# A change to a kernel

A Trainium2 kernel in Tile. Each change is traced through the code before it is run; then its result is given, and at the end why.

## The inputs

From the reference program:

~~~python
D_MODEL = 2048
BATCH = 1
SEQ = 256
DEPTH = 1
ATTN_WIDTH = D_MODEL // 2
ATTN_HEAD_DIM = 128
ATTN_HEADS = ATTN_WIDTH // ATTN_HEAD_DIM
DILATED_BRANCHES = ((128, 1), (512, 4), (2048, 16))
ROPE_THETA = 500000.0
ROPE_DIM = ATTN_HEAD_DIM // 4
HG_WIDTH = D_MODEL - ATTN_WIDTH
HG_EXPAND = 128
HG_HEADS = HG_WIDTH // HG_EXPAND
HG_CHUNK = 64
MIX_WIDTH = ATTN_WIDTH + HG_WIDTH
IN_COLS = 3 * ATTN_WIDTH + 4 * HG_WIDTH
D_FF = 4 * D_MODEL
N_MOD = 6
EPS = 1e-6
N_MIXERS = 3
SB_HEADS = 16
SB_HEAD_DIM = D_MODEL // SB_HEADS
SB_WIDTH = SB_HEADS * SB_HEAD_DIM
Q_BLOCK = 128
GM_CHUNK = 128
GM_GROUPS = 16
GM_WIDTH = D_MODEL
GM_GROUP_DIM = GM_WIDTH // GM_GROUPS
SSD_INNER = 2 * D_MODEL
SSD_HEAD_DIM = 64
SSD_HEADS = SSD_INNER // SSD_HEAD_DIM
SSD_GROUPS = 8
SSD_HPG = SSD_HEADS // SSD_GROUPS
SSD_STATE = 128
SSD_CONV = 4
SSD_CHUNK = 128
SSD_CONV_DIM = SSD_INNER + 2 * SSD_GROUPS * SSD_STATE
SSD_PROJ = SSD_INNER + SSD_CONV_DIM + SSD_HEADS
def setup_inputs(seed=0):
    out = dict(first_inputs(seed))
    for name, value in second_inputs(seed + 1).items():
        if name != "x":
            out[name + "_2"] = value
    return out
def setup_inputs(seed=0):
    import zlib
    import numpy as np
    out = dict(_drawn_inputs(seed))
    spreads = {}
    factors = {'norm1_w': 4.108,
     'q_norm_w': 8.0,
     'k_norm_w': 8.0,
     'attn_out_norm_w': 4.353,
     'hg_lb_logits': 6.899,
     'hg_norm_w': 6.569,
     'norm_mix_g_2': 4.396,
     'norm_mlp_g_2': 3.654,
     'sb_q_norm_g_2': 8.0,
     'sb_k_norm_g_2': 8.0}
    for name, (base, spread) in spreads.items():
        noise = np.random.default_rng([zlib.crc32(name.encode()), seed]).standard_normal(out[name].shape)
        drawn = base * np.exp(spread * noise) if base else spread * noise
        out[name] = __import__('jax').numpy.asarray(drawn.astype(out[name].dtype))
    for name, factor in factors.items():
        out[name] = (out[name] * factor).astype(out[name].dtype)
    return out
~~~

## The kernel

This version passes the check below. Parts that the changes do not touch are left out, as marked.

~~~python
import math
from contextlib import ExitStack
import numpy as np
import concourse.bass as bass
import concourse.tile as tile
from concourse import mybir
from concourse._compat import with_exitstack
F32 = mybir.dt.float32
F32R = mybir.dt.float32r
I32 = mybir.dt.int32
U8 = mybir.dt.uint8
AF = mybir.ActivationFunctionType
ALU = mybir.AluOpType
AX = mybir.AxisListType
P = 128
T = 256
D = 2048
NK = D // P
DH = 128
EPS = 1e-6
NEG = -1.0e30
KC = 2
C_N1, C_N2, C_MIX, C_MLP, C_C, C_AO, C_LB = 0, 16, 32, 48, 64, 80, 88
C_Q, C_K, C_HG, C_SQ, C_SK = 104, 105, 106, 107, 108
# ... lines 25 to 30 left out
def kernel_body(ctx: ExitStack, tc: tile.TileContext, I: dict, out: bass.AP, dbg=None):
    nc = tc.nc
    V, S, G, TE = nc.vector, nc.scalar, nc.gpsimd, nc.tensor
    cp = ctx.enter_context(tc.tile_pool(name="cp", bufs=1))
    xp = ctx.enter_context(tc.tile_pool(name="xp", bufs=1))
    wp = ctx.enter_context(tc.tile_pool(name="wp", bufs=5))
# ... lines 37 to 39 left out
    psA = ctx.enter_context(tc.tile_pool(name="psA", bufs=4, space=bass.MemoryType.PSUM))
    psB = ctx.enter_context(tc.tile_pool(name="psB", bufs=4, space=bass.MemoryType.PSUM))
    def big():
        return tp.tile([P, 1024], F32, tag="w", name="w")
    def bank():
        return psB.tile([P, 512], F32, tag="ps", name="ps")
    def small(n, dt=F32):
        return sp.tile([P, n], dt, tag=f"s{n}", name=f"s{n}")
# ... lines 48 to 51 left out
    def tap(name, t):
        if dbg is not None and name in dbg:
            nc.sync.dma_start(out=dbg[name], in_=t)
    x = xp.tile([P, 2, D], F32, name="x")
    for t in range(2):
        nc.sync.dma_start(out=x[:, t, :], in_=I["x"][0, t * P : (t + 1) * P, :])
    ident = const("ident", [P, P])
    rows = big()[:, 0:P]
    for at, n, src in (
        (C_N1, 16, I["norm1_w"]), (C_N2, 16, I["norm2_w"]), (C_MIX, 16, I["norm_mix_g_2"]),
        (C_MLP, 16, I["norm_mlp_g_2"]), (C_C, 16, I["c"]), (C_AO, 8, I["attn_out_norm_w"]),
        (C_LB, 16, I["hg_lb_logits"]), (C_Q, 1, I["q_norm_w"]), (C_K, 1, I["k_norm_w"]), (C_HG, 1, I["hg_norm_w"]),
        (C_SQ, 1, I["sb_q_norm_g_2"]), (C_SK, 1, I["sb_k_norm_g_2"]),
    ):
        nc.sync.dma_start(out=rows[at : at + n, :], in_=src.rearrange("a (k p) -> (a k) p", p=P))
    ones = cp.tile([P, P], F32, name="ones")
    V.memset(ones, 1.0)
    cols = cp.tile([P, C_ALL], F32, name="cols")
    ps = bank()
    TE.transpose(ps[:, :C_ALL], rows[:C_ALL, :], ident[:C_ALL, :C_ALL])
    V.tensor_copy(cols, ps[:, :C_ALL])
    def col(at, k):
        return cols[:, at + k : at + k + 1]
    def logexp(after=None):
# ... lines 76 to 80 left out
    csil = cp.tile([P, NK], F32, name="csil")
    logexp()
    ctmp = small(NK)
    S.activation(ctmp, cols[:, C_C : C_C + NK], AF.Exp, scale=-1.0)
    V.tensor_scalar(ctmp, ctmp, 1.0, None, ALU.add)
    V.reciprocal(ctmp, ctmp)
    V.tensor_tensor(csil, cols[:, C_C : C_C + NK], ctmp, ALU.mult)
    def ada_steps(sec, done):
        acc = ap.tile([P, D], F32, tag="ada", name="ada")
        G.memset(acc, 0.0)
        nc.sync.dma_start(out=acc[0:1, :], in_=I["b_ada"][0:1, sec * D : (sec + 1) * D])
        for k in range(NK):
            for h in range(2):
                w = wp.tile([P, 1024], F32, tag="raw", name="raw", bufs=4)
                nc.sync.dma_start(
                    out=w,
                    in_=I["w_ada"][0, k * P : (k + 1) * P, sec * D + h * 1024 : sec * D + (h + 1) * 1024],
                )
                a = acc[:, h * 1024 : (h + 1) * 1024]
                V.scalar_tensor_tensor(a, w, csil[:, k : k + 1], a, ALU.mult, ALU.add)
                yield
        done(acc)
    def ada_sum(acc, p):
        ps = bank()
        TE.matmul(ps, ones, acc[:, p * 512 : (p + 1) * 512], start=True, stop=True)
        return ps
    def row_cols(ps, res):
        t = sp.tile([P, 512], F32, tag="row", name="row", bufs=1)
        S.copy(t[0:1, :], ps[0:1, :])
        f = sp.tile([P, P], F32, tag="junk", name="junk", bufs=2)
        nc.scalar.dma_start(out=f[0:4, :], in_=t[0:1, :].rearrange("a (k p) -> a k p", p=P))
        pt = bank()
        TE.transpose(pt[:, 0:4], f[0:4, :], ident[0:4, 0:4])
        S.copy(res, pt[:, 0:4])
    def ada_cols(acc, res):
        for p in range(4):
            ps = bank()
            TE.matmul(ps[0:1, :], ones[:, 0:1], acc[:, p * 512 : (p + 1) * 512], start=True, stop=True)
            row_cols(ps, res[:, 4 * p : 4 * p + 4])
    def ada_rows(acc):
        for p in range(4):
            ps = ada_sum(acc, p)
            S.copy(acc[:, p * 512 : (p + 1) * 512], ps)
        gates.append(acc)
    gates = []
    mod_scale = cp.tile([P, NK], F32, name="mod_scale")
    mod_shift = cp.tile([P, NK], F32, name="mod_shift")
    mod_a = cp.tile([P, NK], F32, name="mod_a")
    def ada_gain(at, k0=0, k1=NK):
        V.scalar_tensor_tensor(mod_a[:, k0:k1], mod_scale[:, k0:k1], 1.0, cols[:, at + k0 : at + k1],
                               ALU.add, ALU.mult)
    def rsqrt(ss, n, scale):
        m = small(n)
        V.tensor_scalar(m, ss, scale, EPS, ALU.mult, ALU.add)
        y = small(n)
        S.activation(y, m, AF.Ln)
        S.activation(y, y, AF.Exp, scale=-0.5)
        u = small(n)
        V.tensor_tensor(u, y, y, ALU.mult)
# ... lines 140 to 154 stand in the diff
            out=raw, in_=w[r0 : r0 + KC * P, c0 : c0 + 512].rearrange("(j p) n -> p j n", p=P)
        )
        hi = wp.tile([P, KC, 512], F32R, tag="hi", name="hi")
        S.copy(hi, raw)
        lo = wp.tile([P, KC, 512], F32R, tag="lo", name="lo")
        V.tensor_tensor(lo, raw, hi.bitcast(F32), ALU.subtract)
# ... lines 161 to 168 stand in the diff
                    k = k0 + j
                    a, b = xh[:, k, t * P : (t + 1) * P], xl[:, k, t * P : (t + 1) * P]
# ... lines 171 to 180 stand in the diff
                for j in range(KC):
                    k = k0 + j
                    a, b = hi[:, j, m * P : (m + 1) * P], lo[:, j, m * P : (m + 1) * P]
# ... lines 184 to 191 stand in the diff
        for j in range(2):
            p = ps[:, j * T : (j + 1) * T]
            S.activation(yh[:, k + j, :], p, AF.Copy, scale=col(g, k + j))
            V.scalar_tensor_tensor(
                yl[:, k + j, :], p, col(g, k + j), yh[:, k + j, :].bitcast(F32), ALU.mult, ALU.subtract
            )
    def block_transposed(b, src=None):
        if src is None:
            src = [x[:, t, b * 512 : (b + 1) * 512] for t in range(2)]
        for h in range(2):
            ps = bank()
            for j in range(2):
                k = 2 * h + j
                for t in range(2):
                    transposes(ps[:, j * T + t * P : j * T + (t + 1) * P], src[t][:, k * P : (k + 1) * P])
            yield 4 * b + 2 * h, ps
    def block_sumsq(b, ss):
        for t in range(2):
            j = big()
# ... lines 211 to 214 left out
    def row_rsqrt(ss):
        s2 = small(2)
        V.tensor_reduce(s2, ss.rearrange("p (t b) -> p t b", t=2), AX.X, ALU.add)
        return rsqrt(s2, 2, 1.0 / D)
    def block_raw(b, src=None):
        t = big()
        for k, ps in block_transposed(b, src):
            S.copy(t[:, (k % 4) * T : (k % 4 + 2) * T], ps)
        return t
    def norm_full(raws, ss, yh, yl):
        r = row_rsqrt(ss)
        d = big()[:, 0:T]
        ps = bank()
        for t in range(2):
            V.tensor_scalar(d[:, t * P : (t + 1) * P], ident, r[:, t : t + 1], None, ALU.mult)
            TE.matmul(ps[:, t * P : (t + 1) * P], ones, d[:, t * P : (t + 1) * P], start=True, stop=True)
        rb = cp.tile([P, T], F32, tag="rb", name="rb")
        S.copy(rb, ps[:, 0:T])
        return rb
    def norm_apply(raws, rb, yh, yl, ks=range(NK)):
        for k in ks:
            y = raws[k // 4][:, (k % 4) * T : (k % 4 + 1) * T]
            V.scalar_tensor_tensor(y, y, mod_a[:, k : k + 1], rb, ALU.mult, ALU.mult)
            S.activation(yh[:, k, :], y, AF.Identity, bias=mod_shift[:, k : k + 1])
            V.scalar_tensor_tensor(
                yl[:, k, :], y, mod_shift[:, k : k + 1], yh[:, k, :].bitcast(F32), ALU.add, ALU.subtract
            )
    def pair(name):
        return [xp.tile([P, NK, T], F32R, tag=f"{name}{i}", name=f"{name}{i}") for i in range(2)]
    def head_norm(accs, r=None):
        ss = small(8)
        for t in range(2):
            for h in range(4):
                S.activation(sp.tile([P, P], F32, tag="junk", name="junk", bufs=2), accs[t][:, h * DH : (h + 1) * DH], AF.Square,
                             scale=1.0 if r is None else r[:, t : t + 1], accum_out=ss[:, t * 4 + h : t * 4 + h + 1])
        rr = rsqrt(ss, 8, 1.0 / DH)
        if r is not None:
            V.tensor_tensor(rr.rearrange("p (t h) -> p t h", t=2), rr.rearrange("p (t h) -> p t h", t=2),
                            r.unsqueeze(2).to_broadcast([P, 2, 4]), ALU.mult)
        y = big()
        for t in range(2):
            for h in range(4):
                S.activation(y[:, t * 512 + h * DH : t * 512 + (h + 1) * DH], accs[t][:, h * DH : (h + 1) * DH],
                             AF.Copy, scale=rr[:, t * 4 + h : t * 4 + h + 1])
        return y
    def heads_transposed(y, g):
        r = big()
        for h in range(2):
            ps = bank()
            for j in range(2):
                for t in range(2):
                    k = 2 * h + j
                    transposes(ps[:, j * T + t * P : j * T + (t + 1) * P],
                               y[:, t * 512 + k * P : t * 512 + (k + 1) * P])
            S.activation(r[:, h * 512 : (h + 1) * 512], ps, AF.Copy, scale=g)
        return r
    def scores(qT, kT, h):
        ps = bank()
        q, k = qT[:, h * T : (h + 1) * T], kT[:, h * T : (h + 1) * T]
        TE.matmul(ps[:, 0:P], q[:, 0:P], k[:, 0:P], start=True, stop=True)
        TE.matmul(ps[:, P : 3 * P], q[:, P:T], k, start=True, stop=True)
        return ps
    def probs_transposed(p):
        ps = bank()
# ... lines 279 to 281 left out
    xT = pair("xT")
    ss = small(8)
# ... lines 284 to 287 left out
    for b in range(4):
        y = big()
        for t in range(2):
            S.activation(y[:, t * 512 : (t + 1) * 512], x[:, t, b * 512 : (b + 1) * 512], AF.Copy,
                         scale=r[:, t : t + 1])
        raws.append(block_raw(b, [y[:, t * 512 : (t + 1) * 512] for t in range(2)]))
    posi = small(2, I32)
    for t in range(2):
        nc.sync.dma_start(out=posi[:, t : t + 1], in_=I["positions"][0, t * P : (t + 1) * P].unsqueeze(1))
# ... lines 297 to 301 left out
    ang, m, n, tmp, na = (sp.tile([P, 32], F32, tag="rope", name="rope", bufs=5) for _ in range(5))
    def rnd(o, a, scale):
        V.tensor_scalar(o, a, scale, ROUND, ALU.mult, ALU.add)
        V.tensor_scalar(o, o, -ROUND, None, ALU.add)
    def minus(o, a, c):
        V.tensor_scalar(tmp, a, c, None, ALU.mult)
        V.tensor_tensor(o, o, tmp, ALU.subtract)
# ... lines 309 to 315 left out
    for c in PIECES[3:5]:
# ... lines 317 to 319 left out
        V.tensor_tensor(na, na, n, ALU.add)
# ... lines 321 to 329 left out
    logexp(S.activation(tmp, ang, AF.Sin, scale=0.5))
    V.tensor_tensor(tmp, tmp, tmp, ALU.mult)
    V.tensor_scalar(cs.rearrange("p t f -> p (t f)"), tmp, -2.0, 1.0, ALU.mult, ALU.add)
    ready = []
    def first_apply(g):
        y = raws[g]
        for j in range(4):
            k = 4 * g + j
            c = slice(j * T, (j + 1) * T)
            S.activation(y[:, c], y[:, c], AF.Identity, scale=mod_a[:, k : k + 1], bias=mod_shift[:, k : k + 1])
        y = y.rearrange("p (k t) -> p k t", t=T)
        h = xT[0][:, 4 * g : 4 * g + 4, :]
        S.copy(h, y)
        V.tensor_tensor(xT[1][:, 4 * g : 4 * g + 4, :], y, h.bitcast(F32), ALU.subtract)
    def ada_first():
        accs = {}
        for sec in (1, 0):
            accs[sec] = ap.tile([P, D], F32, tag="ada", name="ada")
            G.memset(accs[sec], 0.0)
            nc.sync.dma_start(out=accs[sec][0:1, :], in_=I["b_ada"][0:1, sec * D : (sec + 1) * D])
# ... lines 350 to 356 stand in the diff
                    nc.sync.dma_start(
                        out=w,
# ... lines 359 to 373 stand in the diff
            ready.append(g)
    ada_queue.append(ada_first())
    ada_queue.append(ada_steps(2, ada_rows))
    ada_queue.append(ada_steps(4, lambda a: ada_cols(a, mod_scale)))
    ada_queue.append(ada_steps(3, lambda a: ada_cols(a, mod_shift)))
    def rotation(name, at, scale):
        w = cp.tile([P, 32], F32, name="bc_" + name)
        nc.sync.dma_start(out=w, in_=I[name][:, 0:32].to_broadcast([P, 32]))
        rot = cp.tile([P, 4, 2, 16], F32, name="rot_" + name)
        for i, (z, o) in enumerate(((cs, 0), (sn, 16), (cs, 16), (sn, 0))):
            V.tensor_tensor(rot[:, i], z, w[:, o : o + 16].unsqueeze(1).to_broadcast([P, 2, 16]), ALU.mult)
        c = cp.tile([P, 1], F32, name="col_" + name)
        V.tensor_copy(c, col(at, 0))
        V.memset(c[0:32, :], 1.0)
        V.tensor_scalar(c, c, scale, None, ALU.mult)
        return rot, c
    qrot, qcol = rotation("q_norm_w", C_Q, DH ** -0.5)
    krot, kcol = rotation("k_norm_w", C_K, 1.0)
    dil_add = const("dil_add", [P, 3 * P], tag="add")
    lvl = cp.tile([P, 8, P], U8, name="lvl")
    lvi = tp.tile([P, 8, P], I32, tag="w", name="w")
    nc.sync.dma_start(out=lvi, in_=I["const_lvl"])
    V.tensor_copy(lvl, lvi)
    lb = cp.tile([P, 8], F32, name="lb")
    omlb = cp.tile([P, 8], F32, name="omlb")
    l0, l1 = cols[:, C_LB : C_LB + 8], cols[:, C_LB + 8 : C_LB + 16]
    mx, e0, e1 = small(8), small(8), small(8)
    V.tensor_tensor(mx, l0, l1, ALU.max)
    V.tensor_tensor(e0, l0, mx, ALU.subtract)
    V.tensor_tensor(e1, l1, mx, ALU.subtract)
    S.activation(e0, e0, AF.Exp)
    S.activation(e1, e1, AF.Exp)
    V.tensor_tensor(e1, e0, e1, ALU.add)
    V.reciprocal(e1, e1)
    V.tensor_tensor(lb, e0, e1, ALU.mult)
# ... lines 409 to 427 stand in the diff
                else:
                    V.tensor_tensor(o, o, a, ALU.add)
    while len(ready) < 4:
        ada_tick()
# ... lines 432 to 440 stand in the diff
    def win(c0):
        return project(gemm, c0)
    def win_t(c0):
        return project(gemm_t, c0)
    def values(accs, r=None, scale=1.0):
        v = big()
        for t in range(2):
            if r is None:
                S.activation(v[:, t * 512 : (t + 1) * 512], accs[t], AF.Copy, scale=scale)
            else:
                S.activation(v[:, t * 512 : (t + 1) * 512], accs[t], AF.Copy, scale=r[:, t : t + 1])
        return v
    def act_of(accs, func):
        e = big()
        for i in range(2):
# ... lines 456 to 542 stand in the diff
            TE.matmul(os[0][:, d], aT[:, 2 * h * P : (2 * h + 1) * P], v[:, d], start=True, stop=True)
# ... lines 544 to 553 stand in the diff
                for t in range(2):
                    k = 2 * h + j
                    transposes(ps[:, j * T + t * P : j * T + (t + 1) * P],
                               o[:, t * 512 + k * P : t * 512 + (k + 1) * P])
            k = 8 + 4 * g + 2 * h
            pv = ps.rearrange("p (a b) -> p a b", a=2)
# ... lines 560 to 565 stand in the diff
        ca, sb, cb, sa = (rot[:, i].unsqueeze(2).to_broadcast([P, 2, 4, 16]) for i in range(4))
        t = big()
        t1, t2, t3, t4 = (t[:, i * 128 : (i + 1) * 128].rearrange("p (t h d) -> p t h d", t=2, h=4) for i in range(4))
        V.tensor_tensor(t1, a, ca, ALU.mult)
        V.tensor_tensor(t2, b, sb, ALU.mult)
        V.tensor_tensor(t3, b, cb, ALU.mult)
# ... lines 572 to 591 stand in the diff
            l = small(4)
            for j in range(2):
                S.activation(s3[:, j, 0:P], s3[:, j, 0:P], AF.Exp, bias=nm[:, j : j + 1],
                             accum_out=l[:, j : j + 1])
                S.activation(s3[:, j, P : 3 * P], s3[:, j, P : 3 * P], AF.Exp, bias=nm[:, 2 + j : 3 + j],
# ... lines 597 to 602 stand in the diff
                h = 2 * pr + j
                ps = probs_transposed(s3[:, j, :])
                p = pT[:, j * 384 : (j + 1) * 384]
                S.copy(p, ps[:, 0:384])
                v0, v1 = v[:, h * DH : (h + 1) * DH], v[:, 512 + h * DH : 512 + (h + 1) * DH]
                TE.matmul(po[:, j * P : (j + 1) * P], p[:, 0:P], v0, start=True, stop=True)
                TE.matmul(po[:, T + j * P : T + (j + 1) * P], p[:, P : 2 * P], v0, start=True, stop=False)
                TE.matmul(po[:, T + j * P : T + (j + 1) * P], p[:, 2 * P : 3 * P], v1, start=False, stop=True)
            for t in range(2):
                for j in range(2):
# ... lines 613 to 618 stand in the diff
            j = big()
            S.activation(j, at[t], AF.Square, accum_out=ssa[:, t : t + 1])
# ... lines 621 to 626 stand in the diff
                for t in range(2):
# ... lines 628 to 648 stand in the diff
        for t in range(2):
            V.tensor_tensor(tm[:, t * 512 : (t + 1) * 512], accs[t], gate[:, c], ALU.mult)
            V.tensor_tensor(x[:, t, c], x[:, t, c], tm[:, t * 512 : (t + 1) * 512], ALU.add)
# ... lines 652 to 671 stand in the diff
                    S.activation(r, accs[i].rearrange("p (a b) -> p a b", a=2), AF.Relu)
                    V.tensor_tensor(r, r, r, ALU.mult)
                    S.copy(hT[0][:, k : k + 2, :], r)
                    V.tensor_tensor(hT[1][:, k : k + 2, :], r, hT[0][:, k : k + 2, :].bitcast(F32), ALU.subtract)
            if facc is None:
                facc = [big() for _ in range(4)]
            for b in range(4):
                accs = banks2()
                gemm(*hT, w2, c * D, b * 512, accs)
                for t in range(2):
                    f = facc[b][:, t * 512 : (t + 1) * 512]
                    if c == 0:
                        S.copy(f, accs[t])
                    else:
                        V.tensor_tensor(f, f, accs[t], ALU.add)
                if c == 3:
                    done(b, facc[b])
    ada_queue.append(ada_steps(5, ada_rows))
    xT2 = []
    ss2 = small(8)
    def next_block(b, g):
        block_sumsq(b, ss2)
        for k, ps in block_transposed(b):
            split_cols(ps, xT2[0], xT2[1], k, g)
    def done1(b, f):
        if b == 0:
            xT2.extend(pair("xT"))
        c = slice(b * 512, (b + 1) * 512)
        for t in range(2):
            ft = f[:, t * 512 : (t + 1) * 512]
# ... lines 702 to 708 stand in the diff
    sqcol = cp.tile([P, 1], F32, name="sqcol")
    V.tensor_scalar(sqcol, col(C_SQ, 0), DH ** -0.5, None, ALU.mult)
    sb_add = const("sb_add", [P, 3 * P], tag="add")
    wqkv = I["sb_w_qkv_2"][0]
    xT = list(xT2)
    oT = pair("yT")
    def sproj(c0):
        accs = banks2()
        gemm(*xT, wqkv, 0, c0, accs)
        return accs
    def stick(g):
        qT = heads_transposed(head_norm(sproj(512 * g), r1), sqcol)
        kT = heads_transposed(head_norm(sproj(D + 512 * g), r1), col(C_SK, 0))
        v = values(sproj(2 * D + 512 * g), r1)
        for pr in range(2):
            z = big()[:, 0:768]
            for j in range(2):
                ps = scores(qT, kT, 2 * pr + j)
                V.tensor_tensor(z[:, j * 384 : (j + 1) * 384], ps[:, 0:384], sb_add, ALU.add)
            e = big()[:, 0:768]
            S.activation(e, z, AF.Abs)
            S.activation(e, e, AF.Exp, scale=-1.0)
            S.activation(e, e, AF.Ln, bias=1.0)
            nl = big()[:, 0:768]
            V.scalar_tensor_tensor(nl, z, 0.0, e, ALU.max, ALU.add)
            V.scalar_tensor_tensor(z, z, 0.0, e, ALU.min, ALU.subtract)
            sc = big()[:, 0:772].rearrange("p (h s) -> p h s", h=2)
# ... lines 736 to 739 left out
            for j in range(2):
                for a, o, ln in ((0, 0, P), (P, P + 1, T)):
                    V.tensor_tensor_scan(
                        sc[:, j, o : o + ln][:, ::-1], ones[:, 0:1].to_broadcast([P, ln]),
                        n3[:, j, a : a + ln][:, ::-1], 0.0, ALU.mult, ALU.add,
                    )
            V.tensor_tensor(z3[:, :, 0:P], z3[:, :, 0:P], sc[:, :, 1 : P + 1], ALU.subtract)
            V.tensor_tensor(z3[:, :, P : 3 * P], z3[:, :, P : 3 * P], sc[:, :, P + 2 : 386], ALU.subtract)
            S.activation(z, z, AF.Exp)
            aT = big()
            po = bank()
            for j in range(2):
                h = 2 * pr + j
                ps = probs_transposed(z3[:, j, :])
                a = aT[:, j * 384 : (j + 1) * 384]
                S.copy(a, ps[:, 0:384])
                v0, v1 = v[:, h * DH : (h + 1) * DH], v[:, 512 + h * DH : 512 + (h + 1) * DH]
                TE.matmul(po[:, j * T : (j + 1) * T], v0, a[:, 0:T], start=True, stop=False)
                TE.matmul(po[:, j * T + P : (j + 1) * T], v1, a[:, T : 3 * P], start=False, stop=True)
            k = 4 * g + 2 * pr
            pv = po.rearrange("p (a b) -> p a b", a=2)
            S.copy(oT[0][:, k : k + 2, :], pv)
            V.tensor_tensor(oT[1][:, k : k + 2, :], pv, oT[0][:, k : k + 2, :].bitcast(F32), ALU.subtract)
    for g in range(4):
        stick(g)
    tap("oh", oT[0].bitcast(F32))
    ss2 = small(8)
    xT2 = pair("xT")
    wo = I["sb_w_o_2"][0]
    pend = {}
    for b in range(4):
        if b == 0:
            for bb in range(2):
                pend[bb] = banks2()
                gemm(*oT, wo, 0, bb * 512, pend[bb], kr=(0, 12), last=False)
        if b in pend:
            accs = pend.pop(b)
            gemm(*oT, wo, 0, b * 512, accs, kr=(12, 16), first=False)
        else:
            accs = banks2()
            gemm(*oT, wo, 0, b * 512, accs)
        c = slice(b * 512, (b + 1) * 512)
        for t in range(2):
            V.tensor_tensor(x[:, t, c], x[:, t, c], accs[t], ALU.add)
        next_block(b, C_MLP)
    tap("x3", x)
    r2 = sp.tile([P, 2], F32, tag="r2", name="r2", bufs=1)
    r = row_rsqrt(ss2)
    V.tensor_tensor(r2, r, r, ALU.mult)
    def done2(b, f):
        c = slice(b * 512, (b + 1) * 512)
        for t in range(2):
            V.scalar_tensor_tensor(x[:, t, c], f[:, t * 512 : (t + 1) * 512], r2[:, t : t + 1], x[:, t, c],
# ... lines 793 to 798 stand in the diff
    ss = np.concatenate([np.arange(P), np.arange(2 * P)])[None, :]
    d = tt - ss
# ... lines 801 to 807 stand in the diff
                    0.016560440883040428, 0.007292664609849453, 0.0032114461064338684, 0.0014142135623842478,
                    0.0006227724370546639, 0.00027424818836152554, 0.00012076973507646471,
                    5.3182957344688475e-05, 2.34199997066753e-05, 1.0313385246263351e-05, 4.541670477919979e-06],
                   np.float32)
    return {
        "ident": np.eye(P, dtype=np.float32),
        "invf": np.ascontiguousarray(np.broadcast_to(inv, (P, 16))),
        "dil_add": np.where(mul > 0, np.log(np.maximum(mul, 1)), NEG).astype(np.float32),
        "lvl": lvl,
        "sb_add": np.where(d > 0, 0.0, NEG).astype(np.float32),
    }
_INS = ["x", "c", "positions", "norm1_w", "w_ada", "b_ada", "w_in", "q_norm_w", "k_norm_w", "attn_out_norm_w",
        "hg_lb_logits", "hg_norm_w", "w_out", "norm2_w", "w_ff1", "w_ff2", "norm_mix_g_2", "norm_mlp_g_2",
        "sb_w_qkv_2", "sb_q_norm_g_2", "sb_k_norm_g_2", "sb_w_o_2", "mlp_w_in_2", "mlp_w_out_2"]
def kernel(**inputs):
    import concourse.bacc as _bacc
    from concourse.bass_utils import run_bass_kernel_spmd as _run
# ... lines 825 to 833 left out
    o = nc.dram_tensor("out_0_dram", (1, T, D), F32, kind="ExternalOutput").ap()
# ... lines 835 to 838 left out
~~~

## The check

Each version is built for the chip and then run in the instruction-level simulator with its race detector on. The run must end, and the outputs must be finite and agree with the reference within bounds. A version can fail by a data race, a semaphore race, a deadlock, NaN or inf, wrong values, a read of memory that it has not written, or a refusal by the build. The simulator fills memory that was never written with NaN and refuses most reads of bytes that still belong to an earlier tile. Tile gives a tile its slot at its first write; tiles of one tag take their slots in the order in which the code first writes them, while other ready work may be reordered; a deadlock over slots is found when the kernel is built. The race detector takes semaphore waits and drains, with what follows from them, as order. Queue order serves between TensorE's matmuls and transposes, except in the row-tile case below; on another engine it does not order a compute instruction's write after an earlier compute instruction's read, whatever the distance. It also counts as data races, when nothing orders them, two engines on one PSUM bank and 32-partition quadrant, reads included; two matmuls from different row tiles of one tiling mode into one bank and quadrant; and two Pool instructions in which different Q7 cores both read or both write the same 16 partitions, the cores being counted from each operand's start partition. A wait on an engine's compute instruction covers its earlier compute instructions. Most reads of SBUF or PSUM bytes last written under another tensor's name are refused, padding included.

## Change 1, to the kernel above

~~~diff
--- before.py
+++ after.py
@@ -140,15 +140,27 @@
         V.scalar_tensor_tensor(u, u, -0.5, m, ALU.mult, ALU.mult)
         V.scalar_tensor_tensor(y, u, 1.5, y, ALU.add, ALU.mult)
         return y
-    ada_queue = []
-    def ada_tick(n=1):
-        for _ in range(n):
-            while ada_queue:
-                try:
-                    next(ada_queue[0])
-                    break
-                except StopIteration:
-                    ada_queue.pop(0)
+    ada_queue, side_queue = [], []
+    rate = {"ada": 0.0, "side": 0.0}
+    due = {"ada": 0.0, "side": 0.0}
+    def step(queue):
+        while queue:
+            try:
+                next(queue[0])
+                return
+            except StopIteration:
+                queue.pop(0)
+    def ada_tick():
+        step(ada_queue)
+    def tick():
+        for name, queue in (("ada", ada_queue), ("side", side_queue)):
+            due[name] += rate[name]
+            while due[name] >= 1.0:
+                due[name] -= 1.0
+                step(queue)
+    def drain(queue):
+        while queue:
+            step(queue)
     def chunk(w, r0, c0):
         raw = wp.tile([P, KC, 512], F32, tag="raw", name="raw", bufs=4)
         nc.sync.dma_start(
@@ -161,8 +173,8 @@
         return hi, lo
     def banks2():
         return [psA.tile([P, 512], F32, tag="acc", name="acc") for _ in range(2)]
-    def gemm(xh, xl, w, r0, c0, accs, kr=(0, NK), ticks=0, first=True, last=True):
-        for n, k0 in enumerate(range(kr[0], kr[1], KC)):
+    def gemm(xh, xl, w, r0, c0, accs, kr=(0, NK), first=True, last=True):
+        for k0 in range(kr[0], kr[1], KC):
             hi, lo = chunk(w, r0 + k0 * P, c0)
             for t in range(2):
                 for j in range(KC):
@@ -171,10 +183,9 @@
                     TE.matmul(accs[t], a, hi[:, j, :], start=first and k == kr[0], stop=False)
                     TE.matmul(accs[t], a, lo[:, j, :], start=False, stop=False)
                     TE.matmul(accs[t], b, hi[:, j, :], start=False, stop=last and k == kr[1] - 1)
-            if ticks and n % ticks[1] < ticks[0]:
-                ada_tick()
-    def gemm_t(xh, xl, w, r0, c0, accs, kr=(0, NK), ticks=0):
-        for n, k0 in enumerate(range(kr[0], kr[1], KC)):
+            tick()
+    def gemm_t(xh, xl, w, r0, c0, accs, kr=(0, NK)):
+        for k0 in range(kr[0], kr[1], KC):
             hi, lo = chunk(w, r0 + k0 * P, c0)
             for m in range(4):
                 o = accs[m // 2][:, (m % 2) * T : (m % 2 + 1) * T]
@@ -184,8 +195,7 @@
                     TE.matmul(o, a, xh[:, k, :], start=k == kr[0] and m % 2 == 0, stop=False, skip_group_check=True)
                     TE.matmul(o, a, xl[:, k, :], start=False, stop=False, skip_group_check=True)
                     TE.matmul(o, b, xh[:, k, :], start=False, stop=k == kr[1] - 1, skip_group_check=True)
-            if ticks and n % ticks[1] < ticks[0]:
-                ada_tick()
+            tick()
     def transposes(dst, src, n=1):
         TE.transpose(dst, src, ident)
     def split_cols(ps, yh, yl, k, g):
@@ -350,7 +360,8 @@
         for g in range(4):
             for sec, res in ((1, mod_scale), (0, mod_shift)):
                 a = accs[sec][:, g * 512 : (g + 1) * 512]
-                ps = bank() if g == 0 else None
+                ps = bank()
+                tens = (1, 3, 5, 7) if g == 0 else (3,)
                 for k in range(0, NK, 2):
                     w = wp.tile([P, 2, 512], F32, tag="raw", name="raw", bufs=4)
                     c = sec * D + g * 512
@@ -359,15 +370,13 @@
                         in_=I["w_ada"][0, k * P : (k + 2) * P, c : c + 512].rearrange("(j p) n -> p j n", p=P),
                     )
                     for j in range(2):
-                        if g == 0 and k % 8:
-                            TE.matmul(ps[0:1, :], csil[:, k + j : k + j + 1], w[:, j, :], start=k + j == 2,
-                                      stop=False)
+                        if k // 2 in tens:
+                            TE.matmul(ps[0:1, :], csil[:, k + j : k + j + 1], w[:, j, :],
+                                      start=k + j == 2 * tens[0], stop=False)
                         else:
                             V.scalar_tensor_tensor(a, w[:, j, :], csil[:, k + j : k + j + 1], a, ALU.mult, ALU.add)
                     yield
-                if g:
-                    ps = bank()
-                TE.matmul(ps[0:1, :], ones[:, 0:1], a, start=g > 0, stop=True)
+                TE.matmul(ps[0:1, :], ones[:, 0:1], a, start=False, stop=True)
                 row_cols(ps, res[:, 4 * g : 4 * g + 4])
             ada_gain(C_N1, 4 * g, 4 * g + 4)
             first_apply(g)
@@ -409,19 +418,19 @@
     V.tensor_scalar(omlb, lb, -1.0, 1.0, ALU.mult, ALU.add)
     w_in = I["w_in"][0]
     AQ, AK, AV, GQ, GF, GI, GG = (1024 * i for i in range(7))
-    TICK = (1, 1)
     early = [(gemm_t, GF), (gemm_t, GQ), (gemm, GI), (gemm_t, GF + 512), (gemm_t, GQ + 512), (gemm, GI + 512),
              (gemm, AQ), (gemm, AK)]
     held = [xp.tile([P, 8, 512], F32, tag=f"yT{i}", name=f"held{i}") for i in range(2)]
     kept = {}
     for i, (_, c0) in enumerate(early):
         kept[c0] = [held[i // 4][:, (i % 4) * 2 + j, :] for j in range(2)]
+    rate["ada"] = 1.0
     for g in range(3):
         while len(ready) <= g:
             ada_tick()
         for f, c0 in early:
             accs = banks2()
-            f(*xT, w_in, 0, c0, accs, kr=(4 * g, 4 * g + 4), ticks=(1, 1))
+            f(*xT, w_in, 0, c0, accs, kr=(4 * g, 4 * g + 4))
             for o, a in zip(kept[c0], accs):
                 if g == 0:
                     S.copy(o, a)
@@ -432,9 +441,9 @@
     def project(f, c0):
         accs = banks2()
         if c0 not in kept:
-            f(*xT, w_in, 0, c0, accs, ticks=TICK)
+            f(*xT, w_in, 0, c0, accs)
             return accs
-        f(*xT, w_in, 0, c0, accs, kr=(12, 16), ticks=TICK)
+        f(*xT, w_in, 0, c0, accs, kr=(12, 16))
         for o, a in zip(kept[c0], accs):
             V.tensor_tensor(o, o, a, ALU.add)
         return kept[c0]
@@ -456,87 +465,62 @@
             ins = S.activation(e[:, i * 512 : (i + 1) * 512], accs[i], func)
         logexp(ins)
         return e
-    def hgrn(g):
-        accs = win_t(GF + 512 * g)
-        f = act_of(accs, AF.Sigmoid)
+    def gates_of(g):
+        f = act_of(win_t(GF + 512 * g), AF.Sigmoid)
         for h in range(4):
-            s = f[:, h * T : (h + 1) * T]
-            S.activation(s, s, AF.Identity, scale=omlb[:, 4 * g + h : 4 * g + h + 1],
+            c = f[:, h * T : (h + 1) * T]
+            S.activation(c, c, AF.Identity, scale=omlb[:, 4 * g + h : 4 * g + h + 1],
                          bias=lb[:, 4 * g + h : 4 * g + h + 1])
-        la, lc = big(), big()
-        V.tensor_scalar(la, f, 2.0 ** -63, None, ALU.max)
-        V.tensor_scalar(lc, f, 2.0 ** -63, 2.0 ** -126, ALU.min, ALU.max)
-        S.activation(la, la, AF.Ln)
-        S.activation(lc, lc, AF.Ln, scale=2.0 ** 63)
-        V.tensor_tensor(la, la, lc, ALU.add)
-        key = f
-        S.activation(key, f, AF.Identity, scale=-1.0, bias=1.0)
-        b = big()
-        for i in range(16):
-            c = slice(i * 64, (i + 1) * 64)
-            V.tensor_tensor_scan(b[:, c], ones[:, 0:64], la[:, c], 0.0, ALU.mult, ALU.add)
-        q = act_of(win_t(GQ + 512 * g), AF.Silu)
-        def view(t, hh):
-            return t.rearrange("p (n two h) -> p n two h", two=2, h=hh)
+        return f
+    def hgrn(f, q, v, res):
+        K = big()
+        S.activation(K, f, AF.Identity, scale=-1.0, bias=1.0)
+        Q = big()
+        V.tensor_tensor(Q, q, f, ALU.mult)
         aT = big()
         G.memset(aT, 0.0)
-        aT3 = aT.rearrange("p (a b) -> p a b", a=8)
-        first = None
-        for i, hh in enumerate((64, 32, 16, 8, 4, 2, 1)):
-            X = big()
-            xv, bv, kv, qv = view(X, hh), view(b, hh), view(key, hh), view(q, hh)
-            ref = bv[:, :, 0, hh - 1 : hh]
-            nb = 1024 // (2 * hh)
-            V.tensor_tensor(xv[:, :, 0, :], ref.to_broadcast([P, nb, hh]), bv[:, :, 0, :], ALU.subtract)
-            if hh == 64:
-                S.activation(xv[:, :, 0, :], xv[:, :, 0, :], AF.Exp)
-                S.activation(xv[:, :, 1, :], bv[:, :, 1, :], AF.Exp)
-            else:
-                V.tensor_tensor(xv[:, :, 1, :], bv[:, :, 1, :], ref.to_broadcast([P, nb, hh]), ALU.subtract)
-                S.activation(X, X, AF.Exp)
-            V.tensor_tensor(xv[:, :, 0, :], xv[:, :, 0, :], kv[:, :, 0, :], ALU.mult)
-            V.tensor_tensor(xv[:, :, 1, :], xv[:, :, 1, :], qv[:, :, 1, :], ALU.mult)
+        a3 = aT.rearrange("p (a b) -> p a b", a=8)
+        yield
+        def level(i, qq):
             for half in range(2):
                 ps = bank()
                 for j in range(4):
                     c = slice((half * 4 + j) * P, (half * 4 + j + 1) * P)
-                    TE.matmul(ps[:, j * P : (j + 1) * P], X[:, c], X[:, c], start=True, stop=True)
-                V.copy_predicated(aT3[:, half * 4 : half * 4 + 4, :],
-                                  lvl[:, i : i + 1, :].to_broadcast([P, 4, P]),
-                                  ps.rearrange("p (a b) -> p a b", a=4))
-            if i == 0:
-                first = X
-                Y = big()
-                Yv = Y.rearrange("p (h c s) -> p h c s", h=4, c=4)
-                b4 = b.rearrange("p (h c s) -> p h c s", h=4, c=4)
-                X4 = X.rearrange("p (h c s) -> p h c s", h=4, c=4)
-                k4 = key.rearrange("p (h c s) -> p h c s", h=4, c=4)
-                q4 = q.rearrange("p (h c s) -> p h c s", h=4, c=4)
-                eb = small(8)
-                ebv = eb.rearrange("p (h c) -> p h c", h=4)
-                S.activation(ebv, b4[:, :, 1:3, 63], AF.Exp)
-                V.tensor_tensor(Yv[:, :, 1, :], b4[:, :, 1, 63:64].to_broadcast([P, 4, 64]), b4[:, :, 1, :],
-                                ALU.subtract)
-                S.activation(Yv[:, :, 1, :], Yv[:, :, 1, :], AF.Exp)
-                S.activation(Yv[:, :, 2, :], b4[:, :, 2, :], AF.Exp)
-                V.tensor_tensor(Yv[:, :, 1, :], Yv[:, :, 1, :], k4[:, :, 1, :], ALU.mult)
-                V.tensor_tensor(Yv[:, :, 2, :], Yv[:, :, 2, :], q4[:, :, 2, :], ALU.mult)
-                V.tensor_tensor(Yv[:, :, 0, :], X4[:, :, 0, :], ebv[:, :, 0:1].to_broadcast([P, 4, 64]), ALU.mult)
-                V.tensor_tensor(Yv[:, :, 3, :], X4[:, :, 3, :], ebv[:, :, 1:2].to_broadcast([P, 4, 64]), ALU.mult)
-                psc = bank()
-                for h in range(4):
-                    TE.matmul(psc[:, h * P : (h + 1) * P], Y[:, h * T : h * T + P], Y[:, h * T + P : (h + 1) * T],
-                              start=True, stop=True)
-                aC = big()[:, 0:512]
-                S.copy(aC, psc)
-        for half in range(2):
-            ps = bank()
-            for j in range(4):
-                c = slice((half * 4 + j) * P, (half * 4 + j + 1) * P)
-                TE.matmul(ps[:, j * P : (j + 1) * P], key[:, c], q[:, c], start=True, stop=True)
-            V.copy_predicated(aT3[:, half * 4 : half * 4 + 4, :], lvl[:, 7:8, :].to_broadcast([P, 4, P]),
-                              ps.rearrange("p (a b) -> p a b", a=4))
-        v = values(win(GI + 512 * g), scale=DH ** -0.5)
+                    TE.matmul(ps[:, j * P : (j + 1) * P], K[:, c], qq[:, c], start=True, stop=True)
+                p3 = ps.rearrange("p (a b) -> p a b", a=4)
+                d3 = a3[:, half * 4 : half * 4 + 4, :]
+                if i in (5, 6):
+                    hh = 1 << i
+                    for u in range(0, P, 2 * hh):
+                        S.copy(d3[u : u + hh, :, u + hh : u + 2 * hh], p3[u : u + hh, :, u + hh : u + 2 * hh])
+                else:
+                    V.copy_predicated(d3, lvl[:, i : i + 1, :].to_broadcast([P, 4, P]), p3)
+        level(7, q)
+        yield
+        gt = big()
+        gate, at = f, 0
+        for i in range(7):
+            hh = 1 << i
+            n = 1024 // (2 * hh)
+            level(i, Q)
+            yield
+            k4 = K.rearrange("p (n two h) -> p n two h", two=2, h=hh)
+            q4 = Q.rearrange("p (n two h) -> p n two h", two=2, h=hh)
+            g3 = gate.rearrange("p (n two) -> p n two", two=2)
+            V.tensor_tensor(k4[:, :, 0, :], k4[:, :, 0, :], g3[:, :, 1:2].to_broadcast([P, n, hh]), ALU.mult)
+            V.tensor_tensor(q4[:, :, 1, :], q4[:, :, 1, :], g3[:, :, 0:1].to_broadcast([P, n, hh]), ALU.mult)
+            if i < 6:
+                up = gt[:, at : at + n]
+                V.tensor_tensor(up, g3[:, :, 0], g3[:, :, 1], ALU.mult)
+                gate, at = up, at + n
+            yield
+        psc = bank()
+        for h in range(4):
+            TE.matmul(psc[:, h * P : (h + 1) * P], K[:, h * T : h * T + P], Q[:, h * T + P : (h + 1) * T],
+                      start=True, stop=True)
+        aC = big()[:, 0:512]
+        S.copy(aC, psc)
+        yield
         os = [bank(), bank()]
         for h in range(4):
             d = slice(h * DH, (h + 1) * DH)
@@ -544,10 +528,11 @@
             TE.matmul(os[1][:, d], aC[:, d], v[:, d], start=True, stop=False)
             TE.matmul(os[1][:, d], aT[:, (2 * h + 1) * P : (2 * h + 2) * P], v[:, 512 + h * DH : 512 + (h + 1) * DH],
                       start=False, stop=True)
-        return head_norm(os)
-    def hgrn_out(g, o):
-        e = act_of(win(GG + 512 * g), AF.Silu)
+        res.append(head_norm(os))
+        yield
+    def hgrn_out(e, o, g):
         V.tensor_tensor(o, o, e, ALU.mult)
+        yield
         for h in range(2):
             ps = bank()
             for j in range(2):
@@ -560,6 +545,7 @@
             S.activation(mT[0][:, k : k + 2, :], pv, AF.Copy, scale=col(C_HG, 0))
             V.scalar_tensor_tensor(mT[1][:, k : k + 2, :], pv, col(C_HG, 0), mT[0][:, k : k + 2, :].bitcast(F32),
                                    ALU.mult, ALU.subtract)
+            yield
     def rope(y, rot):
         v = y.rearrange("p (t h d) -> p t h d", t=2, h=4)
         a, b = v[:, :, :, 0:16], v[:, :, :, 16:32]
@@ -572,20 +558,24 @@
         V.tensor_tensor(t4, a, sa, ALU.mult)
         V.tensor_tensor(a, t1, t2, ALU.subtract)
         V.tensor_tensor(b, t3, t4, ALU.add)
-    def attention(g, at):
-        y = head_norm(win(AQ + 512 * g))
-        rope(y, qrot)
-        qT = heads_transposed(y, qcol)
-        y = head_norm(win(AK + 512 * g))
-        rope(y, krot)
-        kT = heads_transposed(y, kcol)
-        v = values(win(AV + 512 * g))
+    def rotated(accs, rot, c):
+        y = head_norm(accs)
+        yield
+        rope(y, rot)
+        yield
+        return heads_transposed(y, c)
+    def attention(g, accs_q, accs_k, v, at):
+        qT = yield from rotated(accs_q, qrot, qcol)
+        yield
+        kT = yield from rotated(accs_k, krot, kcol)
+        yield
         for pr in range(2):
             s = big()[:, 0:768]
             for j in range(2):
                 ps = scores(qT, kT, 2 * pr + j)
                 V.tensor_tensor(s[:, j * 384 : (j + 1) * 384], ps[:, 0:384], dil_add, ALU.add)
             s3 = s.rearrange("p (h s) -> p h s", h=2)
+            yield
             nm = small(4)
             V.tensor_reduce(nm[:, 0:2], s3[:, :, 0:P], AX.X, ALU.max, negate=True)
             V.tensor_reduce(nm[:, 2:4], s3[:, :, P : 3 * P], AX.X, ALU.max, negate=True)
@@ -597,6 +587,7 @@
                              accum_out=l[:, 2 + j : 3 + j])
             rl = small(4)
             V.reciprocal(rl, l)
+            yield
             po = bank()
             pT = big()
             for j in range(2):
@@ -613,6 +604,7 @@
                     c = g * 512 + (2 * pr + j) * DH
                     S.activation(at[t][:, c : c + DH], po[:, t * T + j * P : t * T + (j + 1) * P], AF.Copy,
                                  scale=rl[:, 2 * t + j : 2 * t + j + 1])
+            yield
     def attention_out(at):
         ssa = small(2)
         for t in range(2):
@@ -621,6 +613,7 @@
         r = rsqrt(ssa, 2, 1.0 / 1024)
         for t in range(2):
             V.tensor_scalar(at[t], at[t], r[:, t : t + 1], None, ALU.mult)
+        yield
         for h in range(4):
             ps = bank()
             for j in range(2):
@@ -628,21 +621,37 @@
                     k = 2 * h + j
                     transposes(ps[:, j * T + t * P : j * T + (t + 1) * P], at[t][:, k * P : (k + 1) * P])
             split_cols(ps, mT[0], mT[1], 2 * h, C_AO)
-    ho = [hgrn(0), hgrn(1)]
-    tap("ho", ho[0])
+            yield
+    ho = []
+    rate["ada"], rate["side"] = 1.0, SIDE
+    f = gates_of(0)
+    q = act_of(win_t(GQ), AF.Silu)
+    v = values(win(GI), scale=DH ** -0.5)
+    side_queue.append(hgrn(f, q, v, ho))
+    v = values(win(AV))
     at = [big(), big()]
-    attention(0, at)
-    attention(1, at)
+    side_queue.append(attention(0, win(AQ), win(AK), v, at))
+    aq1 = win(AQ + 512)
+    f = gates_of(1)
+    q = act_of(win_t(GQ + 512), AF.Silu)
+    v = values(win(GI + 512), scale=DH ** -0.5)
+    side_queue.append(hgrn(f, q, v, ho))
+    ak1 = win(AK + 512)
+    v = values(win(AV + 512))
+    side_queue.append(attention(1, aq1, ak1, v, at))
+    gg = [act_of(win(GG + 512 * g), AF.Silu) for g in range(2)]
+    drain(side_queue)
     mT = pair("yT")
-    attention_out(at)
+    side_queue.append(attention_out(at))
     for g in range(2):
-        hgrn_out(g, ho[g])
+        side_queue.append(hgrn_out(gg[g], ho[g], g))
+    drain(side_queue)
     tap("mh", mT[0].bitcast(F32))
     ss = small(8)
     raws = []
     for b in range(4):
         accs = banks2()
-        gemm(*mT, I["w_out"][0], 0, b * 512, accs, ticks=TICK)
+        gemm(*mT, I["w_out"][0], 0, b * 512, accs)
         gate = gates[0]
         c = slice(b * 512, (b + 1) * 512)
         tm = big()
@@ -652,20 +661,19 @@
         block_sumsq(b, ss)
         raws.append(block_raw(b))
     tap("x1", x)
-    while ada_queue:
-        ada_tick()
+    drain(ada_queue)
     ada_gain(C_N2)
     xT = pair("xT")
     rb = norm_full(raws, ss, *xT)
     norm_apply(raws, rb, *xT)
     tap("xh2", xT[0].bitcast(F32))
-    def ffn(xT, w1, w2, done, ticks=0):
+    def ffn(xT, w1, w2, done):
         facc = None
         for c in range(4):
             hT = pair("yT")
             for b in range(4):
                 accs = banks2()
-                gemm_t(*xT, w1, 0, c * D + b * 512, accs, ticks=ticks)
+                gemm_t(*xT, w1, 0, c * D + b * 512, accs)
                 for i in range(2):
                     k = b * 4 + i * 2
                     r = big()[:, 0:512].rearrange("p (a b) -> p a b", a=2)
@@ -702,7 +710,8 @@
             V.tensor_tensor(ft, ft, gates[1][:, c], ALU.mult)
             V.tensor_tensor(x[:, t, c], x[:, t, c], ft, ALU.add)
         next_block(b, C_MIX)
-    ffn(xT, I["w_ff1"][0], I["w_ff2"][0], done1, ticks=(1, 2))
+    rate["ada"] = 0.25
+    ffn(xT, I["w_ff1"][0], I["w_ff2"][0], done1)
     tap("x2", x)
     r1 = sp.tile([P, 2], F32, tag="r1", name="r1", bufs=1)
     V.tensor_copy(r1, row_rsqrt(ss2))
@@ -793,6 +802,7 @@
                                    ALU.mult, ALU.add)
             nc.sync.dma_start(out=out[0, t * P : (t + 1) * P, c], in_=x[:, t, c])
     ffn(xT2, I["mlp_w_in_2"][0], I["mlp_w_out_2"][0], done2)
+SIDE = 1.0
 def constants():
     t = np.arange(P)
     tt = np.concatenate([np.repeat(t[:, None], P, 1), np.repeat(t[:, None] + P, 2 * P, 1)], 1)
@@ -801,7 +811,7 @@
     mul = ((d >= 0) & (d <= 128)) * 1 + ((d >= 0) & (d % 4 == 0)) * 1 + ((d >= 0) & (d % 16 == 0)) * 1
     lvl = np.zeros((P, 8, P), np.int32)
     s, q = t[:, None], t[None, :]
-    for i, h in enumerate((64, 32, 16, 8, 4, 2, 1)):
+    for i, h in enumerate((1, 2, 4, 8, 16, 32, 64)):
         lvl[:, i, :] = (s // (2 * h) == q // (2 * h)) & (s % (2 * h) < h) & (q % (2 * h) >= h)
     lvl[:, 7, :] = s == q
     inv = np.array([1.0, 0.44036659598350525, 0.1939227432012558, 0.08539710193872452, 0.03760603070259094,
~~~

### Trace

**Step 1. The diff, hunk by hunk.**
- `ada_queue`/`side_queue`: adds `step`, `tick`, `drain`, with `rate` and `due` counters; trace order only.
- `gemm`, `gemm_t`: the `ticks` argument goes, and `tick()` runs after every chunk.
- `ada_first`: `ps = bank()` (psB, tag `ps`, 4 slots) is now taken for every g. `tens` picks the TensorE chunks, and the last matmul has `start=False`.
- `rate["ada"] = 1.0`; `project` loses `TICK`.
- `gates_of` is split off. `hgrn` is rewritten as a generator with `K`, `Q`, `aT`, `gt`, `aC` (tag `w`), product gates, and `S.copy` on partition slices for levels 5 and 6.
- `hgrn_out`, `rotated`, `attention`, `attention_out` become generators.
- Driver: the side generators interleave with the gemms. More `big()` tiles are live, and psA accumulators are passed to queued generators.
- `ffn` loses `ticks` and runs at `rate["ada"] = 0.25`; `SIDE = 1.0`; the `lvl` order is reversed.

**Step 2. `ada_first` accumulation.** For g=0, `tens=(1,3,5,7)` gives k=2,6,10,14, as `k % 8` did before, with start at `k + j == 2`. For g>0, `tens=(3,)` gives k=6, with `start` at k+j=6; row 7 and the final `ones` matmul accumulate. `ps` is first written at k=6 and held over five yields. Its readers come later in the same generator, and the early gemms use psA only. In this phase `side` has rate 0, so no `bank()` call intervenes. The sum is complete.

**Step 3. `hgrn` arithmetic.** With `K = 1-f` and `Q = q*f`, level 0 pairs s=2m with t=2m+1, and the decay f_t sits in `Q`.
- After level 0, the first-half `K` is multiplied by the second-half gate and the second-half `Q` by the first-half gate. That gives suffix and prefix products inside blocks of 2.
- The rule repeats to i=6, leaving products over 128-blocks, which is what `psc` needs.
- `gt` offsets: n = 512, 256, 128, 64, 32, 16 and `at` = 0, 512, 768, 896, 960, 992, ending at 1008 ≤ 1024.
- `level(7, q)` uses the unmodified `K` and `q`, and the `lvl` order matches `hh = 1 << i`.
- Level 5 copies start at partitions 0 and 64 with 32 rows; level 6 starts at partition 0 with 64 rows. The Trainium skill's "TensorE: Matmul & The Clock Gate" is not needed here, since the matmuls are full tiles.
- The remaining bytes of `aT` come from `G.memset`.

The values hold.

**Step 4. Side queue timing.** `hgrn` has 1+1+14+1+1 = 18 yields. `attention` has 2+1+2+1+6 = 12. A kept projection gives 2 ticks and a full one gives 8.

| Call | Ticks | Cumulative side steps |
|---|---|---|
| `win(AV)` | 8 | 8 |
| `win(AQ)`, `win(AK)` (kept) | 4 | 12 |
| `win(AQ + 512)` (full) | 8 | 20 |
| `gates_of(1)`, `GQ + 512`, `GI + 512` (kept) | 6 | 26 |
| `win(AK + 512)` (full) | 8 | 34 |
| `win(AV + 512)` (full) | 8 | 42 |
| `GG` twice | 16 | 58 |

`hgrn` 0 takes steps 1–18, `attention` 0 takes 19–30, `hgrn` 1 takes 31–48, and `attention` 1 starts at step 49.

**Step 5. Which projections stay in PSUM?** `early` lists `AQ` and `AK` but not `AQ + 512` or `AK + 512`. For those two, `project` takes `if c0 not in kept: ... return accs`. So `aq1` and `ak1` are each two psA tiles of tag `acc`, in a pool with `bufs=4`. They stay live until `head_norm(accs)` reads them inside `attention(1, aq1, ak1, v, at)`.

**Step 6. psA slots, call by call.**
- `aq1 = win(AQ + 512)` takes 2 slots and holds them; 2 remain free.
- `gates_of(1)`: `win_t(GF + 512)` takes the other 2. They are released after `V.tensor_tensor(o, o, a, ALU.add)`.
- `GQ + 512` and `GI + 512` reuse that pair in turn.
- `ak1 = win(AK + 512)` takes the pair and holds it; 0 remain free.
- `v = values(win(AV + 512))` calls `banks2()` for a fifth and sixth live tile.

Can either held pair be released before this gemm must run?

**Step 7. Looking for a way out.** A slot is given at the first write, so the first matmul of `win(AV + 512)` waits for a release of `aq1` or `ak1`. The readers of `aq1` are traced at side step 49, after that whole gemm and inside `win(GG + 512)`'s predecessor `win(GG)`. Ready work may be reordered, so the question is whether `head_norm(aq1)` can finish early.
- The `Square` passes write `junk` (bufs=2) and `small(8)`. Tiles of those tags are written earlier in code by `hgrn` 1's `head_norm(os)` at step 48.
- The last readers are `S.activation(y[:, ...], accs[t][...], AF.Copy, ...)`, with `y = big()` of tag `w`.
- Tiles of one tag are first written in code order. `values` takes `v = big()` and first writes it with `S.activation(v[:, t * 512 : ...], accs[t], AF.Copy, scale=scale)`, before `attention` 1 is even queued.
- So `y` cannot be first written before `v`, and `v`'s first write reads the finished `AV + 512` accumulator.

The same holds for `ak1`, whose `y` is later still (step 52).

**Step 8. The cycle.** The `AV + 512` matmul needs an `acc` slot. The slot needs the release of `aq1` or `ak1`. The release needs the `Copy` into `y`. The first write of `y` follows the first write of `v` in tag `w`. The write of `v` needs the `AV + 512` matmuls. Every link is in printed lines and none depends on timing or on the size of `tp`. A slot deadlock of this kind is found at build.

**Step 9. `tp` pressure.** `at`, `ho[0]`, `f`, `q`, two `v`, `K`, `Q`, `aT`, `gt` and `gg` overlap in tag `w`. The `bufs` of `tp` is in lines 37–39, which are left out, so no count can be closed. A shortage there would also be a slot deadlock, and no pool size changes in the diff.

**Step 10. Remaining places.**
- `held` uses tags `yT0`/`yT1`. `mT = pair("yT")` follows `drain(side_queue)`, after `attention` 0 has read `kept[AQ]` and `kept[AK]`.
- `ho[0]` and `ho[1]` exist after the drain.
- `gates[0]` needs 32 ada ticks after `ada_first`, and more than 60 occur before `w_out`.
- `ada_steps(5)` needs 33 steps. `done1` first runs after 3·64+32+8 = 232 ticks, and 232·0.25 = 58 ≥ 33, so `gates[1]` is present.
- `SIDE` is defined at module level before `kernel_body` is called.

**Step 11. Weighing.** The arithmetic and the ada bookkeeping hold. The psA exhaustion of steps 6–8 occurs on every schedule and is met while the kernel is built, ahead of any race or value check. A shortage in `tp` is only possible, and would fall in the same class. A builder refusal of a new operand, such as the broadcast `g3[:, :, 1:2]`, is not indicated by the printed lines. The forecast is a deadlock over `acc` slots at `win(AV + 512)`.

Verdict before the run: it deadlocks (chance of passing: 3 in 100).

### Result

The version deadlocked.

~~~text
DeadlockException: Deadlock detected!
Tile c_sb_add_11864 (needed by I-11865, InstDMACopy from kernel.py::50) is waiting for a slot of tag 'add' of pool 'cp' (bufs=1); all of that tag's slots are held by c_dil_add_295.
Tile ada_4212 (needed by I-4213, InstMemset from kernel.py::90) is waiting for a slot of tag 'ada' (without tag= or offset=, a tile's tag is its name) of pool 'ap' (bufs=2); all of that tag's slots are held by ada_1925, ada_3076.
Tile acc_3364 (needed by I-3372, InstMatmult from kernel.py::183) is waiting for a slot of tag 'acc' (without tag= or offset=, a tile's tag is its name) of pool 'psA' (bufs=4); all of that tag's slots are held by acc_2495, acc_2496, acc_3097, acc_3098.
Tile hi_3515 (needed by I-3516, InstTensorCopy from kernel.py::170) is waiting for a slot of tag 'hi' (without tag= or offset=, a tile's tag is its name) of pool 'wp' (bufs=5); all of that tag's slots are held by hi_3368, hi_3401, hi_3425, hi_3458, hi_3482.
Tile raw_3617 (needed by I-3618, InstDMACopy from kernel.py::95) is waiting for a slot of tag 'raw' (without tag= or offset=, a tile's tag is its name) of pool 'wp' (bufs=4); all of that tag's slots are held by raw_3513, raw_3537, raw_3570, raw_3599.
If the tiles on a line above must be live at the same time, raise bufs= for their tag or give some of them another tag.
  line 845, in kernel: with tile.TileContext(nc) as tc:
~~~

## Trying a fix

Steps 5 to 8 found this fault. The message's acc_3364, needed by the matmul at kernel.py::183, waits in psA (bufs=4) while acc_2495 and acc_2496 (aq1) and acc_3097 and acc_3098 (ak1) hold every slot. A repair must empty both pairs promptly without another big() tile.

~~~diff
--- before.py
+++ after.py
@@ -632,10 +632,14 @@
     at = [big(), big()]
     side_queue.append(attention(0, win(AQ), win(AK), v, at))
-    aq1 = win(AQ + 512)
+    def parked(c0, spot):
+        for o, a in zip(kept[spot], win(c0)):
+            V.tensor_copy(o, a)
+        return kept[spot]
+    aq1 = parked(AQ + 512, GF)
     f = gates_of(1)
     q = act_of(win_t(GQ + 512), AF.Silu)
     v = values(win(GI + 512), scale=DH ** -0.5)
     side_queue.append(hgrn(f, q, v, ho))
-    ak1 = win(AK + 512)
+    ak1 = parked(AK + 512, GQ)
     v = values(win(AV + 512))
     side_queue.append(attention(1, aq1, ak1, v, at))
~~~

The parked ranges kept[GF] and kept[GQ] have had their last reads when they are overwritten, and mT takes the yT slots only after the side queue drains. Each accumulator pair is then released by its copies, with no new tile. By count, about eleven w tiles overlap at most, both before and after the old stopping point; the left-out size of tp is the main risk. A race or value fault hidden by the deadlock may also appear, but seems less likely than a pass. Chance of passing: 82 in 100.

The patched version passed the check.

The run confirms that the build completes and the values agree, not that each hunk is needed; the patched version was not run on a chip. The patch cures the fault and keeps the deferred attention, at the price of four vector copies. "must empty both pairs" is false by the slot count: one parked pair would leave two `acc` slots to rotate. "without another big() tile" is not shown either, since the size of `tp` is left out.

## Why change 1 failed

The deciding rule is the check's: tiles of one tag are first written in code order. That puts the release of the `acc` pairs behind a `w` tile that itself needs the blocked matmuls.

The earlier kernel called `head_norm(win(AQ + 512 * g))` and its `AK` counterpart at once, so each pair was read before the next `banks2()`.

On a chip. The build stops while the instructions are being ordered, so no program exists and nothing reaches a chip.

The trace in hindsight. Steps 5 to 8 decided it.

Step 2 has one false clause: "as `k % 8` did before". The old test `g == 0 and k % 8` sent k = 2, 4, 6, 10, 12, 14 to TensorE, while `tens = (1, 3, 5, 7)` sends k = 2, 6, 10, 14. Chunks 4 and 12 now go through `V.scalar_tensor_tensor` into `a`, so the sum is still complete.

The step counts in step 4 hold on recount: the four ticks of `win(AQ)` and `win(AK)` come before `attention` 0 is queued, but they step `hgrn` 0.

Step 9 rested on left-out lines; the message lists no `w` shortage, and the patched version met none. Its list is also too long for one moment: `gg[0]` is first written after the `y` of `hgrn` 1's `head_norm(os)`, and by then the `f`, `q`, `K`, `Q` and `gt` of `hgrn` 1 have had their last reads. Its pass also bears out in the simulator the conclusions of steps 2, 3 and 10.

To carry over. When a PSUM accumulator is handed to a deferred generator, count the live tiles of its tag against `bufs` at each later allocation. Then check whether its last reader, or anything that this reader waits for, depends on the blocked slot. Here the last reader first-writes a tile that follows, in tag order, one that needs that slot.
